# A change to a kernel

A Trainium2 kernel in raw Bass. Each change is traced through the code before it is run; then its result is given, and at the end why.

## The inputs

From the reference program:

~~~python
D_MODEL = 1024
BATCH = 1
SEQ = 256
DEPTH = 2
N_META = 16
D_ATTN = D_MODEL // 2
D_RNN = D_MODEL - D_ATTN
N_HEADS = 8
QK_NOPE = 64
QK_ROPE = 32
QK_HEAD = QK_NOPE + QK_ROPE
V_HEAD = D_ATTN // N_HEADS
Q_LORA = 384
KV_LORA = 256
ROPE_BASE = 10000.0
N_RNN_BLOCKS = 8
RNN_BLOCK = D_RNN // N_RNN_BLOCKS
CONV_W = 4
LRU_C = 8.0
D_FF = 2816
N_EXPERTS = 8
TOP_K = 2
D_FF_EXPERT = 1408
Q_BLOCK = 128
EPS = 1e-6
N_DENSE = (DEPTH + 1) // 2
N_MOE = DEPTH // 2
SPLITS = (Q_LORA, Q_LORA + KV_LORA, Q_LORA + KV_LORA + QK_ROPE, Q_LORA + KV_LORA + QK_ROPE + D_RNN)
D_IN = Q_LORA + KV_LORA + QK_ROPE + 2 * D_RNN
kernel_name = "hymba_mla_rglru_moe_trunk"
~~~

The reference program's inputs, by name, type and shape:

~~~text
x: float32 [1, 256, 1024]
positions: int32 [1, 256]
meta_tokens: float32 [16, 1024]
norm_mix_g: float32 [2, 1024]
w_in: float32 [2, 1024, 1696]
q_norm_g: float32 [2, 384]
w_uq: float32 [2, 384, 768]
kv_norm_g: float32 [2, 256]
w_ukv: float32 [2, 256, 1024]
q_head_g: float32 [2, 96]
k_head_g: float32 [2, 96]
conv_w: float32 [2, 4, 512]
conv_b: float32 [2, 512]
w_a: float32 [2, 8, 64, 64]
b_a: float32 [2, 512]
w_i: float32 [2, 8, 64, 64]
b_i: float32 [2, 512]
lru_lambda: float32 [2, 512]
attn_out_g: float32 [2, 512]
rnn_out_g: float32 [2, 512]
w_out: float32 [2, 1024, 1024]
norm_ffn_g: float32 [2, 1024]
ffn_w_gate: float32 [1, 1024, 2816]
ffn_w_up: float32 [1, 1024, 2816]
ffn_w_down: float32 [1, 2816, 1024]
router_w: float32 [1, 1024, 8]
moe_w_gate: float32 [1, 8, 1024, 1408]
moe_w_up: float32 [1, 8, 1024, 1408]
moe_w_down: float32 [1, 8, 1408, 1024]
~~~

## The kernel

This version passes the check below. Parts that the changes do not touch are left out, as marked.

~~~python
import concourse.bass as bass
from concourse import mybir
from concourse.alu_op_type import AluOpType as ALU
from contextlib import ExitStack, contextmanager
import numpy as np
F32 = mybir.dt.float32
F32R = mybir.dt.float32r
I32 = mybir.dt.int32
U32 = mybir.dt.uint32
ACT = mybir.ActivationFunctionType
AX = mybir.AxisListType
P = 128
D = 1024
KD = D // P
SEQ, NMETA = 256, 16
T = SEQ + NMETA
DEPTH = 2
DH2 = D // 2
CH = DH2 // P
NH, NOPE, ROPE = 8, 64, 32
QKH = NOPE + ROPE
VH = DH2 // NH
QL, KVL = 384, 256
QC, KVC = QL // P, KVL // P
D_IN = QL + KVL + ROPE + 2 * DH2
CONV = 4
FF = 2816
FC = FF // P
NE, FE = 8, 1408
FEC = FE // P
EPS = 1e-6
TILES = [(0, NMETA), (NMETA, P), (NMETA + P, P)]
RAW = 4
SLOT = 3072
SPL = 4
PIECE = 1536
# ... lines 37 to 44 stand in the diff
C_ID, C_LT = 0, P
C_MASK = 2 * P
C_IOTA = C_MASK + T
C_E8 = C_IOTA + 2 * P
C_ROT = C_E8 + NE
C_FREQ = C_ROT + P
C_PAIR = C_FREQ + 1
C_QR = C_PAIR + 6
C_KR = C_QR + 8
C_LATQ, C_LATK = C_KR + 4, C_KR + 5
C_OWN = C_LATK + 1
C_TOK = C_OWN + ROPE
C_LAST = C_TOK + 2
C_QUART = C_LAST + 2
C_RANK = C_QUART + 1
C_CAP = C_RANK + NE
C_ALL = C_CAP + NE
def constants():
    c = np.zeros((P, C_ALL), np.float32)
    c[:, C_ID:C_ID + P] = np.eye(P)
    c[:, C_LT:C_LT + P] = np.tril(np.ones((P, P)), -1)
    c[:, C_MASK + T - P:C_MASK + T] = np.triu(np.full((P, P), -1e30), 1)
    c[:, C_IOTA:C_IOTA + 2 * P] = np.arange(2 * P)
    c[:, C_E8:C_E8 + NE] = np.arange(NE)
    for g in range(P // ROPE):
        for m in range(ROPE * g, ROPE * g + ROPE // 2):
            c[m + ROPE // 2, C_ROT + m] = -1.0
            c[m, C_ROT + m + ROPE // 2] = 1.0
        c[g * ROPE:(g + 1) * ROPE, C_QR + g // 2 * 4 + g % 2] = 1 / QKH
    freq = np.float32(10000.0) ** (-np.arange(0, ROPE, 2, dtype=np.float32) / np.float32(ROPE))
    c[:, C_FREQ] = np.tile(freq, 2 * P // ROPE)
    c[0:NOPE, C_PAIR + 2], c[NOPE:P, C_PAIR + 3] = 1 / QKH, 1 / QKH
    c[:, C_KR + 2:C_KR + 4] = 1 / QKH
    c[:, C_LATQ], c[:, C_LATK] = 1 / QL, 1 / KVL
    for h in range(NH):
        c[h * NMETA:(h + 1) * NMETA, C_OWN + h] = 1.0
    for t in range(2):
        c[:, C_TOK + t] = np.arange(t * P, (t + 1) * P)
        c[:, C_LAST + t] = -np.arange(t * P, (t + 1) * P)
    c[:, C_QUART] = np.arange(P) // TOK
    c[:, C_RANK:C_RANK + NE] = ORDER_OF
    c[:, C_CAP:C_CAP + NE] = [TOK * n for n in CAPS]
    return c
ROWS = {}
_n = 0
for _name, _k in (("norm_mix_g", KD), ("norm_ffn_g", KD), ("q_norm_g", QC), ("kv_norm_g", KVC), ("attn_out_g", CH),
                  ("rnn_out_g", CH), ("conv_w", CONV * CH), ("conv_b", CH), ("b_a", CH), ("b_i", CH),
                  ("lru_lambda", CH), ("q_head_g", 1), ("k_head_g", 1), ("q_rope_g", 1)):
    ROWS[_name] = (_n, _k)
    _n += DEPTH * _k
NROWS = _n
def columns(inputs):
    c = np.zeros((P, P), np.float32)
    for name, (first, per) in ROWS.items():
        a = inputs["q_head_g" if name == "q_rope_g" else name]
        if name == "q_rope_g":
            c[:, first:first + DEPTH] = np.tile(a[:, NOPE:QKH], (1, P // ROPE)).T
        elif per == 1:
            c[0:QKH, first:first + DEPTH] = a.T
        else:
            c[:, first:first + DEPTH * per] = a.reshape(DEPTH * per, P).T
    return c
def expert_rows(inputs):
    both = []
    for name in ("moe_w_gate", "moe_w_up"):
        a = inputs[name][0].reshape(NE, KD // 2, 2, P, FE)
        both.append(np.ascontiguousarray(a.transpose(0, 1, 3, 2, 4)).reshape(NE, KD // 2, P, 2 * FE))
    rows = [QUART * j + P * m + p for m in range(2) for j in range(4) for p in range(P)]
    for b in range(3):
        rows += [QUART * b + 2 * P + p for p in range(QUART - 2 * P)]
        rows += [QUART * 3 + 2 * P + TOK * b + p for p in range(TOK)]
    a = inputs["moe_w_down"][0][:, rows].reshape(NE, FEC, P, D)
    return both[0], both[1], np.ascontiguousarray(a.transpose(0, 2, 1, 3)).reshape(NE, P, FEC * D)
def tokens_last(inputs):
    rows = np.concatenate([inputs["meta_tokens"].reshape(NMETA, D), inputs["x"].reshape(SEQ, D)])
    return np.ascontiguousarray(rows.T.reshape(KD, P, T).transpose(1, 0, 2))
def tiles(l):
    return (0, 1, 2) if l < DEPTH - 1 else (1, 2)
def first_token(l):
    return TILES[tiles(l)[0]][0]
class Block:
    def __init__(self, bank, order, before, per_order=0, per_before=0):
        self.bank, self.order, self.before = bank, order, before
# ... lines 128 to 134 left out
        self.order, self.before, self.blocks, self.turn = 0, [0] * 8, {}, 0
    def add(self, name, bank=None):
# ... lines 137 to 273 left out
TILES0 = [sum(CAPS[:i]) for i in range(NE + 1)]
SLOTS = TOK * TILES0[NE]
HALF = (SLOTS - TOK * CAPS[0]) // 2
# ... lines 277 to 310 left out
def build(nc, ins, out):
# ... lines 312 to 314 left out
    with ExitStack() as ctx:
        def sem(name):
            return ctx.enter_context(nc.semaphore(name))
        def sb(name, shape, dt=F32, to=ctx):
            return to.enter_context(nc.sbuf_tensor(name, shape, dt))
# ... lines 320 to 346 left out
        rnv = sb("rnv", [P, 3])
        rnr = sb("rnr", [P, 3])
        rnd = sb("rnd", [P, 3])
        rt = sb("rt", [P, 3, NH])
        rv = sb("rv", [P, 5])
        hba = sb("hba", [P, DEPTH * CH])
        hbi = sb("hbi", [P, DEPTH * CH])
        gqk = sb("gqk", [P, DEPTH])
        sp4 = sb("sp4", [P, DEPTH * CH])
        spt = sb("spt", [P, 4, DEPTH * CH])
        small = sb("small", [P, 3, 5, NH])
        eps = sb("eps", [P, 1])
        nsp4 = sb("nsp4", [P, DEPTH * CH])
        scr = sb("scr", [P, 32])
        rw = sb("rw", [P, KD, NE])
        rr3 = sb("rr3", [P, 3])
        mixer = ExitStack()
        xr = sb("xr", [P, CH, T + CONV - 1], to=mixer)
        gt = sb("gt", [P, CH, T], to=mixer)
        xc = sb("xc", [P, CH, T], to=mixer)
        ta = sb("ta", [P, CH, T], to=mixer)
        tb = sb("tb", [P, CH, T], to=mixer)
        kr = sb("kr", [P, 3, T], to=mixer)
        qT = sb("qT", [P, NH, T], to=mixer)
        kT = sb("kT", [P, NH, T], to=mixer)
        vt = sb("vt", [P, 3, DH2], to=mixer)
        other = ExitStack()
        ksq = sb("ksq", [P, NH, T], to=other)
        other.close()
        mx = sb("mx", [P, 2, CH, T], F32R, to=mixer)
        latent = ExitStack()
        cq = sb("cq", [P, QC, T], to=latent)
        ckv = sb("ckv", [P, KVC, T], to=latent)
        latent.close()
        pT = sb("pT", [P, 3, 2 * P], to=mixer)
        osb = sb("osb", [P, 2, DH2], to=mixer)
        pm = kr[:, :, :].rearrange("p a t -> p (a t)")[:, DH2:DH2 + 2 * P].rearrange("p (a n) -> p a n", a=2)
        ckvm = osb[:, 1, P:P + KVC * P].rearrange("p (k n) -> p k n", k=KVC)
        mixer.close()
        other = ExitStack()
        rnh = sb("rnh", [P, CH, T + CONV - 1], F32R, to=other)
        rnl = sb("rnl", [P, CH, T], F32R, to=other)
        other.close()
        dense = ExitStack()
        ahi = sb("ahi", [P, FC, T], F32R, to=dense)
        alo = sb("alo", [P, FC, T], F32R, to=dense)
        aff = sb("aff", [P, 2, T], to=dense)
        tff = sb("tff", [P, 2, T], to=dense)
        gsf = sb("gsf", [P, 2, T], to=dense)
        dense.close()
        load = ExitStack()
        below = sb("below", [P, 3 * D + 2 * P], to=load)
        posi = sb("posi", [P, SEQ], I32, to=load)
        rope = sb("rope", [P, 4, T], to=load)
        load.close()
        moe = ExitStack()
        sel = sb("sel", [P, 2, NE + 1], to=moe)
        gate = sb("gate", [P, 2, NE + 1], to=moe)
        pos = sb("pos", [P, 2, NE + 1], to=moe)
        lgt = sb("lgt", [P, 2, NE], to=moe)
        pick = sb("pick", [P, 2, 2, NE], to=moe)
        top = sb("top", [P, 2, 8], to=moe)
        topi = sb("topi", [P, 2, 8], U32, to=moe)
        topf = sb("topf", [P, 2, 8], to=moe)
        rtmp = sb("rtmp", [P, 6, NE], to=moe)
        flag = sb("flag", [P, 1], I32, to=moe)
        wtok = sb("wtok", [P, 2, NE], to=moe)
        cnt = sb("cnt", [P, 2, NE], to=moe)
        key = sb("key", [P, NE], to=moe)
        rank = sb("rank", [P, NE], to=moe)
        perm = sb("perm", [P, NE, NE], to=moe)
        turned_to = sb("turned_to", [P, 2, NE, NE], to=moe)
        posr = sb("posr", [P, 2, NE], to=moe)
        facts = sb("facts", [P, 2, NE], to=moe)
        gater = sb("gater", [P, 2, NE], to=moe)
        eid = sb("eid", [P, NE], I32, to=moe)
        gcol = sb("gcol", [P, 2, NE, 4], to=moe)
        gsel = sb("gsel", [P, 2, 4], to=moe)
        slotg = sb("slotg", [P, 2, 3, 3], to=moe)
        sloti = sb("sloti", [P, 2, 3], I32, to=moe)
        onehot = sb("onehot", [P, 2, SLOTS], F32R, to=moe)
        xs = sb("xs", [P, KD, SLOTS], to=moe)
        sg = sb("sg", [P, 3, QUART], to=moe)
        beyond_qT = sb("beyond_qT", [P, 48], to=moe)
        first = ExitStack()
        temp = sb("temp", [P, SLOT], to=first)
        first.close()
        products = ExitStack()
        hact = sb("hact", [P, 3, QUART], to=products)
        hx = sb("hx", [P, 2, 3, QUART], to=products)
        other = ExitStack()
        acc = sb("acc", [P, 2, D], to=other)
        other.close()
        ysb = sb("ysb", [P, 2, 3, D // 4], to=products)
        end = sb("end", [P, SLOT], to=products)
        products.close()
        moe.close()
        landed = [sem(f"landed{n}") for n in range(RAW)]
        hi_done = sem("hi_done")
        lo_done = sem("lo_done")
        expert_in = [sem(f"expert_in{n}") for n in range(PLACES)]
        chunk_used = sem("chunk_used")
        filled = sem("filled")
        emptied = [sem(f"emptied{b}") for b in range(8)]
        x_in = [sem(f"x{n}_in") for n in range(PARTS)]
        first_in = [sem(f"first{n}_in") for n in range(PARTS - 1)]
        part_used = sem("part_used")
        con_in = sem("con_in")
        vec_in = sem("vec_in")
        pos_in = sem("pos_in")
        rw_in = sem("rw_in")
        gdiag_in = sem("gdiag_in")
        grow_in = sem("grow_in")
        out_done = sem("out_done")
        zeroed = sem("zeroed")
        ready0 = sem("ready0")
        vec_done = sem("vec_done")
        hba_done = sem("hba_done")
        h_done = sem("h_done")
        nsq_done = sem("nsq_done")
        uhi_done = sem("uhi_done")
        ulo_done = sem("ulo_done")
        u_done = sem("u_done")
        squares = sem("squares")
        rows_root = sem("rows_root")
        rows_done = sem("rows_done")
        var_done = sem("var_done")
        rstd_done = sem("rstd_done")
        rsb_done = sem("rsb_done")
        cq_raw = sem("cq_raw")
        lat_done = sem("lat_done")
        krg_done = sem("krg_done")
        krsq_done = sem("krsq_done")
        xc_done = sem("xc_done")
        ti_done = sem("ti_done")
        th_done = sem("th_done")
        s_done = sem("s_done")
        decay_done = sem("decay_done")
        root_done = sem("root_done")
        v0_done = sem("v0_done")
        spread_done = sem("spread_done")
        pm_done = sem("pm_done")
        b_done = sem("b_done")
        gt_done = sem("gt_done")
        gsq_done = sem("gsq_done")
        ginner = sem("ginner")
        gtanh = sem("gtanh")
        osq_done = sem("osq_done")
        rnn_done = sem("rnn_done")
        ksq_done = sem("ksq_done")
        qrot_done = sem("qrot_done")
        n2_filled = sem("n2_filled")
        n2_part = sem("n2_part")
        n2_root = sem("n2_root")
        n1_root = sem("n1_root")
        rn_power = sem("rn_power")
        qscale_done = sem("qscale_done")
        sc_done = sem("sc_done")
        exp_done = sem("exp_done")
        pv_done = sem("pv_done")
        on_done = sem("on_done")
        mixhi = sem("mixhi")
        mixlo = sem("mixlo")
        rnlo = sem("rnlo")
        gs_done = sem("gs_done")
        sgff = sem("sgff")
        aff_done = sem("aff_done")
# ... lines 514 to 521 left out
        nsum_done = sem("nsum_done")
# ... lines 523 to 596 left out
        def tile_of(i, g):
            at = TOK * (TILES0[i] + g)
            return slice(at, at + TOK)
        def quarter(j):
            return slice(TOK * j, TOK * (j + 1))
# ... lines 602 to 740 left out
        def _(pool):
# ... lines 742 to 857 left out
            for i in range(NE):
# ... lines 859 to 861 left out
                for g in range(CAPS[i]):
# ... lines 863 to 878 left out
        def _(act):
# ... lines 880 to 1184 left out
            def spread_out(side, g):
                act.activation(hx[:, side, g, 0:2 * P], ps[:, 3 + g, 0:2 * P], ACT.Copy)
                act.activation(hx[0:QUART - 2 * P, side, g, 2 * P:QUART], ps[0:QUART - 2 * P, 3 + g, 2 * P:QUART], ACT.Copy)
                for b in range(3):
                    q = act.activation(hx[P - TOK:P, side, g, 2 * P + TOK * b:2 * P + TOK * (b + 1)],
                                       ps[quarter(b), 3 + g, QUART:QUART + TOK], ACT.Copy)
                q.then_inc(turn_out, 1)
            def tanh_gates(i):
# ... lines 1193 to 1195 left out
                for g in range(CAPS[i]):
                    act.activation(sg[:, g, :], ps[:, g, 0:QUART], ACT.Tanh, scale=slotg[:, i % 2, g, 1:2]).then_inc(tanh_done, 1)
            def turned_tiles(i):
                for g in range(0, CAPS[i], 2):
                    act.wait_ge(turn_full, TILES0[i] + g + 1)
                    spread_out(i % 2, g)
            def results(i):
# ... lines 1203 to 1208 left out
                for g in range(CAPS[i]):
# ... lines 1210 to 1215 left out
            act.activation(xs[:, 0:4, 0:TOK * CAPS[0]], ps[:, 3, 0:4 * TOK * CAPS[0]].rearrange("p (k n) -> p k n", k=4), ACT.Copy)\
# ... lines 1217 to 1221 left out
            for u in range(0, 2 * KD, 2):
                act.wait_ge(xg_full, 2 + u + 1)
                act.activation(xs[:, u // 2, TOK * CAPS[0]:TOK * CAPS[0] + HALF], ps[:, GATHER_BANKS[u % 5], 0:HALF], ACT.Copy)\
# ... lines 1225 to 1235 left out
            with act.If(more > 0):
                with act.Fori(0, 2 * NE) as q:
                    act.wait_ge(xg_full, 2 + 2 * KD + 1 + q)
                    for b in range(2):
                        v = ps[:, 3 + b, 0:4 * 3 * TOK].rearrange("p (k n) -> p k n", k=4)
                        x = act.activation(xs[:, 4 * b:4 * b + 4, 0:3 * TOK], v, ACT.Copy)
# ... lines 1242 to 1257 left out
        def _(dve):
# ... lines 1259 to 1675 left out
            hot(0, 0, pos, TOK * CAPS[0]).then_inc(hot_done, 1)
# ... lines 1677 to 1698 left out
            dve.tensor_copy(xs[:, 4:KD, 0:TOK * CAPS[0]], ps[:, 4, 0:4 * TOK * CAPS[0]].rearrange("p (k n) -> p k n", k=4))\
                .then_inc(xg_dve, 1)
            for i in range(1, NE):
                q = hot(i, TOK * TILES0[i], posr, TOK * CAPS[i])
# ... lines 1703 to 1740 left out
            def spread_out(side, g):
                dve.tensor_copy(hx[:, side, g, 0:2 * P], ps[:, 3 + g, 0:2 * P])
                dve.tensor_copy(hx[0:QUART - 2 * P, side, g, 2 * P:QUART], ps[0:QUART - 2 * P, 3 + g, 2 * P:QUART])
                for b in range(3):
                    q = dve.tensor_copy(hx[P - TOK:P, side, g, 2 * P + TOK * b:2 * P + TOK * (b + 1)],
                                        ps[quarter(b), 3 + g, QUART:QUART + TOK])
                q.then_inc(turn_out, 1)
            def slots_of(i):
# ... lines 1749 to 1752 left out
                slots(i % 2, CAPS[i])
            def silu_of(i):
                dve.wait_ge(tanh_done, TILES0[i + 1])
                silu(CAPS[i])
            shares()
            slots_of(0)
            for u in range(1, 2 * KD, 2):
                dve.wait_ge(xg_full, 2 + u + 1)
                dve.tensor_copy(xs[:, u // 2, TOK * CAPS[0] + HALF:SLOTS], ps[:, GATHER_BANKS[u % 5], 0:HALF]).then_inc(xg_dve, 1)
            silu_of(0)
            for i in range(NE):
# ... lines 1764 to 1766 left out
                products(i % 2, CAPS[i])
# ... lines 1768 to 1773 left out
            with dve.If(more > 0):
                for p in range(2):
# ... lines 1776 to 1780 left out
                    link(dve.tensor_scalar(posr[:, :, :], posr[:, :, :], -TOK * (3.0 if p else 2.0), None, ALU.add))
                    with dve.Fori(0, NE) as i:
                        q = NE * p + i
                        dve.wait_ge(scattered, 16 * TILES0[NE] + 48 * q)
                        for t in range(2):
                            dve.tensor_scalar(onehot[:, t, 0:3 * TOK], con[:, C_IOTA:C_IOTA + 3 * TOK],
# ... lines 1787 to 1802 left out
        def _(pe):
# ... lines 1804 to 2236 left out
            def gather_first(part, b):
                for c in range(4):
                    for t in range(2):
                        at = t * D + (4 * b + c) * P
                        q = pe.matmul(ps[:, 3 + b, 3 * TOK * c:3 * TOK * (c + 1)], part[:, at:at + P], onehot[:, t, 0:3 * TOK],
                                      start=part is tokh and not c and not t, stop=part is tokl and t == 1, skip_group_check=True)
                return q
            def slot_values(at, cap, gates):
                for g in range(cap):
                    for t in range(2):
                        for j in range(4):
                            hot = onehot[:, t, at + TOK * g:at + TOK * (g + 1)].bitcast(F32)
# ... lines 2249 to 2264 left out
            def down_row(i, side, g, w, kk, k):
                bk, cols = down_at(i, g)
                for j in range(4):
                    at = k * D + j * (D // 4)
                    q = pe.matmul(ps[quarter(j), bk, cols], hx[:, side, g, TOK * kk:TOK * (kk + 1)], w[:, at:at + D // 4],
# ... lines 2270 to 2292 left out
            def gather_rest():
                pe.wait_ge(rest_hot, 1)
                for u in range(2 * KD):
# ... lines 2296 to 2300 left out
                    for part in (tokh, tokl):
                        for t in range(2):
                            at = t * D + kk * P
                            q = pe.matmul(ps[:, GATHER_BANKS[u % 5], 0:HALF], part[:, at:at + P],
                                          onehot[:, t, 3 * TOK + hf * HALF:3 * TOK + (hf + 1) * HALF],
# ... lines 2306 to 2310 left out
            for what, i in WEIGHTS:
# ... lines 2312 to 2328 left out
                for c in range(4):
# ... lines 2330 to 2338 left out
                    elif what == "down" and i == NE - 1 and c == 3:
                        last_down(i, i % 2, CAPS[i], last, w)
                        pe.wait_ge(tile_down, CAPS[i])
                        pe.nop().then_inc(chunk_used, 2)
                    elif what == "down":
                        down(i, i % 2, CAPS[i], w, c)
                    else:
                        project(0 if what == "gate" else 3, lambda kk, g: xs[:, kk, tile_of(i, g)], CAPS[i], w, c)
                    if what == "gate" and i and c == 1:
                        for g in range(CAPS[i - 1]):
# ... lines 2349 to 2352 left out
                        slot_values(TOK * TILES0[i], CAPS[i], lambda t: gcol[:, t, i, :])
                    if what == "down" and i == NE - 2 and not c:
                        for g in range(CAPS[NE - 1]):
# ... lines 2356 to 2358 left out
                if what == "gate" and not i:
                    pe.wait_ge(gates_done, 1)
                    pe.wait_ge(xg_act, 1)
                    slot_values(0, CAPS[0], lambda t: gcol[:, t, 0, :])
# ... lines 2363 to 2411 left out
~~~

## The check

Each version is built for the chip and then run in the instruction-level simulator with its race detector on. The run must end, and the outputs must be finite and agree with the reference within bounds. A version can fail by a data race, a semaphore race, a deadlock, NaN or inf, wrong values, a read of memory that it has not written, or a refusal by the build. The simulator fills memory that was never written with NaN and refuses most reads of bytes that still belong to an earlier tile. The race detector takes semaphore waits and drains, with what follows from them, as order. Queue order serves between TensorE's matmuls and transposes, except in the row-tile case below; on another engine it does not order a compute instruction's write after an earlier compute instruction's read, whatever the distance. It also counts as data races, when nothing orders them, two engines on one PSUM bank and 32-partition quadrant, reads included; two matmuls from different row tiles of one tiling mode into one bank and quadrant; and two Pool instructions in which different Q7 cores both read or both write the same 16 partitions, the cores being counted from each operand's start partition. A wait on an engine's compute instruction covers its earlier compute instructions. Most reads of SBUF or PSUM bytes last written under another tensor's name are refused, padding included.

## Change 1, to the kernel above

~~~diff
--- before.py
+++ after.py
@@ -37,8 +37,8 @@
 GC = 256
 QUART = FE // 4
 TOK = 32
-CAPS = (3, 2, 3, 2, 3, 2, 3, 3)
-ORDER_OF = (0, 1, 4, 2, 5, 3, 6, 7)
+CAPS = (3, 2, 3, 2, 3, 2, 3, 2)
+ORDER_OF = (0, 1, 5, 2, 6, 3, 7, 4)
 EXTRA = 4
 SPARE, LATE, END, TEMP = RAW + EXTRA, RAW + EXTRA + 1, RAW + EXTRA + 3, RAW + EXTRA + 4
 PLACES = TEMP + 1
~~~

### Trace

1. The diff has one hunk with two constants. `CAPS[7]` goes from 3 to 2. `ORDER_OF` goes from (0,1,4,2,5,3,6,7) to (0,1,5,2,6,3,7,4). Derived from these are `TILES0`, `SLOTS`, `HALF`, the constant columns `C_RANK` and `C_CAP`, the sizes of `onehot` and `xs`, every address allocated after them in the `moe` stack, and the loop bounds of the last expert on Pool, ScalarE, VectorE and TensorE.

2. Numbers. `TILES0` was 0,3,5,8,10,13,15,18,21 and is now 0,3,5,8,10,13,15,18,20. `SLOTS` goes from 672 to 640. `HALF` goes from (672-96)/2 = 288 to (640-96)/2 = 272, a whole number.

3. Do the gather halves still cover `xs`? ScalarE writes columns 96 to 368 on even u, and VectorE writes `TOK * CAPS[0] + HALF:SLOTS`, 368 to 640, which is 272 wide and equals its source `0:HALF`. TensorE reads `onehot` at 96 and 368, each 272 wide, for u = 0, 7 and 15 alike. 272 fp32 are 1088 bytes, inside one bank. The coverage is complete.

4. Is the new order a permutation that suits the capacities? Read as place to rank, the places with two tiles were 1, 3 and 5, with ranks 1, 2 and 3. Now they are 1, 3, 5 and 7, with ranks 1, 2, 3 and 4. All eight ranks appear once. If the rank 4 expert has more than 64 tokens, `C_CAP` gives 64 and the `more > 0` branch exists for the rest. Its shifts are by 2 and 3 tiles with windows of `3 * TOK`, which do not depend on place 7 having three tiles. How `more` is computed is left out.

5. Counts for i = 0, 3 and 7. ScalarE issues tanh increments for g in `range(CAPS[i])`, and VectorE waits `tanh_done` for `TILES0[i + 1]`: 3, 10 and 20. The increments reach 3, 10 and 20. At i = 7, `turned_tiles` visits g = 0 and waits for 19, within 20. The end wait `tile_down` uses `CAPS[i]` = 2, and the fallback uses `16 * TILES0[NE]` = 320. The printed counts follow the constant. The bodies of `last_down` and `down_at` are left out.

6. `onehot` shrinks from 2*672*4 = 5376 to 5120 bytes, and `xs` from 8*672*4 = 21504 to 20480. Space is no issue, but what follows moves down by 1280 bytes. The question is what stood just below those tensors. The pad `beyond_qT = sb("beyond_qT", [P, 48], to=moe)` stands before `temp`, and its name states a boundary.

7. Mixer stack bytes, relative to the common start: `xr` 4400, four tensors of 4352, `kr` 3264 and `qT` 8704 give 33776. With `xr` padded to 32 bytes (4416), `qT` ends at 33792.

8. Moe stack: the small tensors from `sel` to `sloti` sum to 2364 bytes. Rounding each to 32 adds 72 for the three of 72 bytes, 28 for `flag`, 24 for `slotg` and 8 for `sloti`, giving 2496. Adding 5376, 21504, 4224 for `sg` and 192 for the pad gives 33792. Before the change `temp` therefore began exactly where `qT` ends. Now it begins at 32512, over the last 1280 bytes of `qT`, which is most of head 7 and part of head 6.

9. Can that overlap be harmless? `temp` is the weight place `TEMP`, 12288 bytes, filled by DMA; it already overlaps `kT` (33792 to 42496) and part of `vt`. Its DMA must wait for the readers of those. Whether that wait also covers the last access to `qT` is in omitted lines. If the wait follows TensorE's last `vt` use, earlier TensorE reads of `qT` are covered, but accesses by other engines need not be. The exact 192-byte pad suggests the prefetch starts on a condition that does not cover `qT`.

10. `end` moves from 52608 to 51328. It overlapped `mx` (48640 to 57344), `pT` and `osb` before and still does, with 1280 more bytes of `mx`. `hact` now also reaches into `qT`, but its writers follow the expert products. Neither names a new tensor that looks live, though earlier bytes of `mx` are newly under a DMA.

11. Weighing. Slot arithmetic, gathers, counts and routing follow the constants. The one thing that does not follow is the fixed pad of 48 words: the prefetch into `temp` now lands on `qT` bytes. A data race between that DMA and a `qT` access is the foremost expected fault. The ordering wait is unseen, so a pass remains possible if it already covers `qT`.

Verdict before the run: it fails with a data race (chance of passing: 38 in 100).

### Result

The version failed with a data race.

~~~text
RaceCondition: Single-core race (core 0)
WRITE(temp) without proper synchronization with prior op READ(qT) which is Pool instruction #83, but this WRITE is only synchronized with Pool instructions through #77. The current op is SDMA packets on HWDGE queue of SP (qSPDynamicHW) engines 0,1,2,3,4,5,6,7,8,9,10,11,12,13,14,15 (#78 on engine 0).
Prior Instruction I-1232 :  PL TensorTensor wait:S[nsq_done]>=31 out=[dt.float32@qT_set+16:[[2176, 128], [1, 256]]] in=[dt.float32@qT_set+16:[[2176, 128], [1, 256]], dt.float32@qT_set+1648:[[2176, 128], [1, 256]]] op=AluOpType.add  update:S[nsum_done]++1
Current Instruction I-221 :  SP DMACopy wait:S[filled]>=262 out=[dt.float32@temp_set:[[3072, 128], [1, 2816]]] in=[dt.float32@in_expert_up_dram_set+1081344:[[2816, 128], [1, 2816]]] queue=qSPDynamicHW mode=Copy oob_is_err=True cce_op=AluOpType.bypass single_packet=False ant_dge_precooked=True  update:S[expert_in12]+=16
~~~

## Trying a fix

Steps 8 and 11 found it. The write to `temp`, completing on `expert_in12` (place `TEMP`), now starts at 32512; Pool #83's `qT+1648` read of head 6 ends at 32704. The DMA covers Pool only through #77. The pad must return the 1280 bytes: 48 + 320 = 368 words.

~~~diff
--- before.py
+++ after.py
@@ -428,5 +428,5 @@
         xs = sb("xs", [P, KD, SLOTS], to=moe)
         sg = sb("sg", [P, 3, QUART], to=moe)
-        beyond_qT = sb("beyond_qT", [P, 48], to=moe)
+        beyond_qT = sb("beyond_qT", [P, 368], to=moe)
         first = ExitStack()
         temp = sb("temp", [P, SLOT], to=first)
~~~

The sum 2496 + 5120 + 20480 + 4224 + 1472 is 33792, so `temp` again begins where `qT` ends, and `hact`, `hx`, `ysb` and `end` regain their passing addresses; the total space does not grow. Only `xs` and `sg` stay lower. The risk is a second fault hidden by this early one: the left-out bodies of `last_down` and `down_at`, or a bank wait, may assume three tiles for expert place 7. The printed counts follow `CAPS`, so a pass is more likely. Chance of passing: 72 in 100.

The patched version passed the check.

The pass confirms that returning 1280 bytes to the pad closes the race, and shows no second fault behind it; the patched version was not run on a chip. The patch cures the fault by placement, adds no wait and keeps the change, giving up only the freed bytes.

"Only `xs` and `sg` stay lower" is false: the pad `beyond_qT` also starts 1280 bytes lower. The fixed 368 needs recounting whenever `SLOTS` changes.

## Why change 1 failed

Two `sb` tensors whose stacks are closed and reopened may share bytes, and then a DMA into one needs waits or explicit drains, with what follows from them, that cover every engine's last earlier compute access to the shared bytes under the other's name. In the passing kernel this DMA needed no order against `qT`, because the pad ended exactly where `qT` ends and their bytes were disjoint.

A chip would be exposed too: the Trainium skill's page "Trainium Architecture — The Big Picture" calls unsynced concurrent access to the same memory a real hazard.

The trace in hindsight. Step 8 decided it, with the sizes of step 6 and the mixer sum of step 7; recounted, 33792 before and 32512 after both hold.

One detail is false. Step 8 says the overlap is "most of head 7 and part of head 6". The 320 words hold all 272 words of head 7 and the last 48 of head 6.

Step 9 rested on left-out lines: it guessed that the prefetch wait does not cover `qT`, with engines other than TensorE the likelier gap. The message settles that doubt with a Pool read.

The shifts of `end` and `hact` in step 10 are undone by the same pad, and the patched version passes. The arithmetic of steps 2 to 5 holds, with the last expert at two tiles.

To carry over. When a constant sizes tensors in a stack of overlaid SBUF buffers, recompute the start of each later buffer, and check any fixed pad that kept one off bytes that the waits of its writers do not cover.
